# A change to a kernel

A Trainium2 kernel in raw Bass. Each change is traced through the code before it is run; then its result is given, and at the end why.

## The inputs

From the reference program:

~~~python
D_MODEL = 1024
BATCH = 1
SEQ = 256
DEPTH = 2
GRID_W = 64
CTX_LEN = 256
N_BRANCH = 3
BRANCH_W = 1024
Q_BLOCK = 128
EPS = 1e-6
ROPE_BASE = 10000.0
NEG_INF = -1e30
MLA_HEADS = 8
MLA_NOPE = 64
MLA_ROPE = 32
MLA_V = 128
MLA_Q_RANK = 384
MLA_KV_RANK = 256
DIFF_HEADS = 8
DIFF_HD = 64
DIFF_V = 2 * DIFF_HD
SWA_HEADS = 16
SWA_KV_HEADS = 4
SWA_GROUP = SWA_HEADS // SWA_KV_HEADS
SWA_HD = 64
WINDOW = 128
IN_SPLITS = (MLA_Q_RANK, MLA_KV_RANK, MLA_ROPE,
             DIFF_HEADS * 2 * DIFF_HD, DIFF_HEADS * 2 * DIFF_HD, DIFF_HEADS * DIFF_V,
             SWA_HEADS * SWA_HD, SWA_KV_HEADS * SWA_HD, SWA_KV_HEADS * SWA_HD,
             N_BRANCH * BRANCH_W, N_BRANCH * D_MODEL)
D_IN = sum(IN_SPLITS)
DEPTH_2 = 4
N_MIXERS = 3
CHUNK = 128
A_WIDTH = 2 * D_MODEL
A_GROUPS = 8
A_GROUP_DIM = A_WIDTH // A_GROUPS
HEAD_DIM = 128
B_HEADS = D_MODEL // HEAD_DIM
B_PATTERNS = ((128, 1), (512, 4), (2048, 16))
N_B_GROUPS = len(B_PATTERNS)
B_WIDTH = B_HEADS * HEAD_DIM
def setup_inputs(seed=0):
    out = dict(first_inputs(seed))
    for name, value in second_inputs(seed + 1).items():
        if name != "x":
            out[name + "_2"] = value
    return out
def setup_inputs(seed=0):
    import zlib
    import numpy as np
    out = dict(_drawn_inputs(seed))
    spreads = {}
    factors = {'b_mod': 3.304,
     'norm_g': 3.666,
     'mla_q_norm': 8.0,
     'mla_kv_norm': 8.0,
     'diff_subln': 6.383,
     'swa_sink': 8.0,
     'b_q_gain_2': 5.345,
     'b_k_gain_2': 6.35}
    for name, (base, spread) in spreads.items():
        noise = np.random.default_rng([zlib.crc32(name.encode()), seed]).standard_normal(out[name].shape)
        drawn = base * np.exp(spread * noise) if base else spread * noise
        out[name] = __import__('jax').numpy.asarray(drawn.astype(out[name].dtype))
    for name, factor in factors.items():
        out[name] = (out[name] * factor).astype(out[name].dtype)
    return out
~~~

## The kernel

This version passes the check below. Parts that the changes do not touch are left out, as marked.

~~~python
import math
from contextlib import ExitStack
import concourse.bass as bass
import numpy as np
from concourse import mybir
F32 = mybir.dt.float32
F32R = mybir.dt.float32r
ALU = mybir.AluOpType
ACT = mybir.ActivationFunctionType
AX_X = mybir.AxisListType.X
P = 128
D = 1024
KD = D // P
CTX_TILES = (0, 1)
LAT_TILES = (2, 3)
ALL_TILES = CTX_TILES + LAT_TILES
# ... lines 17 to 23 left out
OFF_SQ, OFF_SKV, OFF_Z, OFF_GM = 3744, 4768, 5280, 8352
SKV = SG * SD
BH = 8
NBG = 3
POOLS = (2, 4, 8, 16)
RAW_SLOTS = 5
# ... lines 30 to 37 stand in the diff
FIRST = 2
B_LAG = 3
# ... lines 40 to 48 left out
class Signals:
    def __init__(self, nc, ctx, known):
        self.nc, self.ctx, self.known = nc, ctx, known
        self.sems, self.count, self.seen = {}, {}, {}
    def sem(self, name):
        if name not in self.sems:
            self.sems[name] = self.ctx.enter_context(self.nc.semaphore(name))
        return self.sems[name]
    def up(self, name, key=None):
        self.count[name] = self.count.get(name, 0) + 1
        self.seen[name, key] = (name, self.count[name])
        return self.sem(name), 1
# ... lines 61 to 64 left out
    def at(self, name, key=None):
        if not self.known:
            return self.sem(name), 1
        other, value = self.known[name, key]
        if other == "emptied":
            return self.emptied(value)
        return self.sem(other), value
    def nth(self, name, n):
        return self.sem(name), n
# ... lines 74 to 80 left out
    def emptied(self, key):
        b, n = self.bank(key)
        return self.sem(f"bank{b}_emptied"), n
    def empties(self, key):
        return self.sem(f"bank{self.bank(key)[0]}_emptied"), 1
class Unit:
    def __init__(self, kind, key, tiles, left, src, rows, col, width, **more):
        self.kind, self.key, self.tiles, self.left, self.width = kind, key, tiles, left, width
        kt = rows // P
        self.chunks = [(src, k, min(KT, kt - k), col, width) for k in range(0, kt, KT)]
        self.kt = kt
        self.more = more
        self.at = []
        self.rider = None
        self.inner = []
        self.pfirst = self.plast = None
def plan():
    steps, chunks, to_split = [], [], []
    def modulation_unit(l, j):
        return Unit("mod", ("mod", l, j), (0,), ("cond",), ("w_mod", l), D, 512 * j, 512)
    def gemm(*args, rider=None, inner=(), **more):
        return place(Unit(*args, **more), rider, inner)
    def place(u, rider=None, inner=()):
        if rider:
            u.rider = modulation_unit(*rider)
        u.inner = [modulation_unit(*m) for m in inner]
        u.pfirst = len(to_split)
        for n, chunk in enumerate(u.chunks):
            if n == INNER:
                for m in u.inner:
                    m.at = list(range(len(chunks), len(chunks) + len(m.chunks)))
                    chunks.extend(m.chunks)
            u.at.append(len(chunks))
            if u.kind != "mod":
                to_split.append(len(chunks))
            chunks.append(chunk)
            if rider:
                u.rider.at.append(len(chunks))
                chunks.append(u.rider.chunks[n])
        u.plast = len(to_split) - 1
        steps.append(("gemm", u, None))
        modulation_due()
        if rider:
            owed.append(rider)
        return u
    def with_turn(before):
        n = max(n for n, step in enumerate(steps) if step[0] == "gemm")
        steps[n] = ("gemm", steps[n][1], before)
# ... lines 129 to 134 left out
    for l in (0, 1):
        qt = ALL_TILES if l == 0 else LAT_TILES
        w_in = ("w_in", l)
# ... lines 138 to 144 stand in the diff
            steps.append(("split_h", l, 0))
        else:
            steps.append(("norm", l, ALL_TILES))
# ... lines 148 to 151 left out
        gemm("mla_c", ("kvc", l), ALL_TILES, ("h", l), w_in, D, OFF_KV, KVR + ROT, off=QR,
             inner=((0, 1), (0, 3)) if l == 0 else ())
# ... lines 154 to 161 stand in the diff
            pend.append(gemm("mla_kv", ("ukv", l, j), ALL_TILES, ("ckv", l), ("mla_w_ukv", l), KVR, 384 * j, 384, j=j))
            if len(pend) > 1:
                with_turn(pend.pop(0))
            if j == 2:
                steps.append(("turn_c", l, "q", qt))
        for j in range(2):
# ... lines 168 to 173 stand in the diff
            riders = {("gm", 0, 0): (0, 4), ("t", 0, 0): (0, 5), ("t", 0, 1): (1, 0), ("z", 1, 1): (1, 1),
                      ("gm", 1, 0): (1, 2), ("t", 1, 0): (1, 3), ("t", 1, 1): (1, 4),
# ... lines 176 to 196 left out
        pend = []
# ... lines 198 to 216 left out
        pend = [gemm("swa_k", ("sk", l), ALL_TILES, ("h", l), w_in, D, OFF_SKV, SKV, name="sk")]
# ... lines 218 to 227 left out
        for j in range(2):
            if j and l:
# ... lines 230 to 236 stand in the diff
        steps.append(("turn_h2", i, 1))
# ... lines 238 to 240 left out
        if kind == 0:
# ... lines 242 to 247 stand in the diff
            steps.append(("a_mix", i, j))
# ... lines 249 to 257 left out
        elif kind == 1:
            src = ("b_w_in_2", j)
            pend = []
            for which in range(2):
                for g in range(NBG):
                    for q in range(2):
                        pend.append(gemm("b_qk", ("bqk", which, g, q), LAT_TILES, lay, src, D,
# ... lines 265 to 279 stand in the diff
                if q:
                    steps.append(("turn_h2", i + 1, 0))
                gemm("add", ("x2", i, q), LAT_TILES, ("by",), ("b_w_out_2", j), D, 512 * q, 512, j=q)
        else:
# ... lines 284 to 293 left out
            for q in range(2):
                if q:
# ... lines 296 to 302 stand in the diff
C_PART = {"q": ("qc", slice(0, QR), 0), "kv": ("kvc", slice(QR, QR + KVR), 4)}
# ... lines 304 to 316 left out
def program(nc, dram, out, known):
    ctx = ExitStack()
    with ctx:
        S = Signals(nc, ctx, known)
        steps, chunks, to_split = plan()
        units = [s[1] for s in steps if s[0] == "gemm"]
        top = [(nc.sbuf_base + 63) // 64 * 64]
        def place(name, shape, dt=F32, at=None):
            size = 4 * int(np.prod(shape[1:]))
            where = top[0] if at is None else at
            if at is None:
                top[0] += (size + 31) // 32 * 32
            return nc.alloc_sbuf_tensor_at(name, shape, dt, offset=where)
        X_AT = top[0]
        X = place("x", [P, 4, D])
        H_AT = top[0]
        HH = place("h_high", [P, KD, 512], F32R)
        HL = place("h_low", [P, KD, 512], F32R)
        RAW = place("w_raw", [P, RAW_SLOTS, KT, 512])
        WH_AT = top[0]
        WH = place("w_high_part", [P, PART_SLOTS, KT, 512], F32R)
        WL = place("w_low_part", [P, PART_SLOTS, KT, 512], F32R)
        MORE = place("w_raw_more", [P, 2 * PART_SLOTS, KT, 512], at=WH_AT)
        STG = place("stage", [P, 3072])
        PTS = place("probs_turned", [P, 1536])
        MODROW = PTS[:, 1024:1280]
        RT = place("rope_tmp", [P, 512])
        R = top[0]
# ... lines 345 to 363 left out
        MC = place("mla_c", [P, 4, QR + KVR + ROT], at=R + 3 * K16 + 20480)
        CH = place("c_high", [P, 5, 512], F32R, at=R + 3 * K16)
        CL = place("c_low", [P, 5, 512], F32R, at=R + 3 * K16 + 10240)
        XN = place("x_normed", [P, 4, D], at=R + 3 * K16)
# ... lines 368 to 373 left out
        JUNK = place("squares_junk", [P, 2, D], at=R)
        U = place("a_u", [P, 2, 2048], at=R)
        VV = place("a_v", [P, 2, 2048], at=R + K16)
        WIDEH = place("wide_high", [P, 16, 256], F32R, at=R + 2 * K16)
# ... lines 378 to 381 left out
        QTB = place("b_q_turned", [P, NBG, BH, 256], at=R)
        KTB = place("b_k_turned", [P, NBG, BH, 256], at=R + 24576)
# ... lines 384 to 391 left out
        IDENT = place("ident", [P, P])
        ONES = place("ones", [P, P])
        CSH = place("rope_hd", [P, 2, 2, 64])
        CSM = place("rope_mla", [P, 2, 2, 32])
        CSB = place("rope_b", [P, 2, 2, 32])
        SMASK = place("tril", [P, 1, P])
        VCOL = place("vec_cols", [P, NVEC])
# ... lines 399 to 402 left out
        UNUSED = place("table_results", [P, 32])
# ... lines 404 to 411 stand in the diff
        NSINK = place("neg_sink", [P, 2, SH])
        NM = place("neg_max", [P, 8, 2])
        LS = place("row_sums", [P, 2, 2, 16])
# ... lines 415 to 419 left out
        STAT = place("stats", [P, 3, 32])
        BST = place("b_stats", [P, 4, 3, 4])
# ... lines 422 to 424 left out
        banks = [ctx.enter_context(nc.psum_tensor(f"bank{b}", [P, 512], F32)) for b in range(8)]
        POOL = {"wide": (0, 1, 2, 3), "turn": (4, 5), "out": (6, 7), "turn4": (4, 5, 6, 7)}
# ... lines 427 to 430 left out
        def spare(n):
            return STG[:, 2048 + 512 * (n % 2):2560 + 512 * (n % 2)]
        def ps(key):
            return banks[S.bank(key)[0]]
# ... lines 435 to 438 left out
        def k_low(l, r, h, n, cols):
            if r == 2:
                return KL_K[:, h:h + n, cols]
            if l == 0:
                return KL_X[:, h:h + n, cols]
            return KL_Y[:, h:h + n, cols] if h < 4 else KL_ACC[:, h - 4:h - 4 + n, cols]
# ... lines 445 to 468 stand in the diff
            if n >= 4:
# ... lines 470 to 523 left out
        def parted(u, t):
            l, cols = u.key[1], slice(P * t, P * t + P)
# ... lines 526 to 541 left out
        def _(sp):
# ... lines 543 to 550 stand in the diff
                sp.dma_start(raw[:, 0:kt, 0:width], chunk_src(c)).then_inc(landed, 16)
            rows("c_ctx", dram["c_ctx"].rearrange("(k p) -> k p", p=P), 0, KD, 2)
            rows("c", dram["c"].rearrange("a (k p) -> (a k) p", p=P), KD, KD, 2)
            sp.dma_start(IDENT[:, :], dram["k_ident"]).then_inc(S.sem("ident_landed"), 16)
            for t in ALL_TILES:
                x = dram["ctx"] if t in CTX_TILES else dram["x"]
                sp.dma_start(X[:, t, :], x[0, P * (t % 2):P * (t % 2) + P, :]).then_inc(S.sem(f"x{t}_landed"), 16)
            for c in range(len(chunks)):
                weights(c)
            for t in LAT_TILES:
                for j in range(2):
                    sp.wait_ge(*S.at("x_updated", (5, t, j)))
                sp.dma_start(out[0, P * (t - 2):P * (t - 2) + P, :], X[:, t, :]).then_inc(S.sem("stored"), 16)
            sp.wait_ge(S.sem("stored"), 32)
        @block.gpsimd
        def _(pool):
            nc.gpsimd.memset(ONES[:, :], 1.0).then_inc(*S.up("ones"))
            def load(dst, src, name):
                pool.dma_start(dst, src).then_inc(S.sem(name), 16)
# ... lines 570 to 584 left out
            rows("c_scale", dram["c_scale_2"].rearrange("l (k p) -> (l k) p", p=P), VEC2["c_scale"], 16, 1)
            rows("b_q", dram["b_q_gain_2"].rearrange("l g p -> (l g) p"), VEC2["b_q"], 3, 1)
# ... lines 587 to 594 stand in the diff
                    load(LAMV[:, l, n, :], dram[name][l:l + 1, :].to_broadcast([P, 64]), "small_landed")
                load(SINK[:, l, :], dram["swa_sink"][l:l + 1, :].to_broadcast([P, SH]), "small_landed")
# ... lines 597 to 600 left out
            for m in range(2):
                pool.wait_ge(*S.filled(("s", 0, 1, ALL_TILES[-1], DH - 1, m)))
            pool.wait_ge(S.sem("acc_saved"), 16)
            load(ACC[:, :, :].rearrange("p t d -> p (t d)"), acc_spill, "acc_back")
            load_window(0, ALL_TILES)
            for h in (SH - 2, SH - 1):
                pool.wait_ge(*S.filled(("s", 0, 2, ALL_TILES[-1], h, 0)))
# ... lines 608 to 630 left out
            load(MT[:, :, 256:384], dram["k_pool"][:, P:256, P:256].rearrange("g p n -> p g n"), "pool_landed")
            load_spatial(1)
# ... lines 633 to 639 stand in the diff
            uses = [0] * 8
# ... lines 641 to 644 left out
            def take(pool, key):
                b = POOL[pool][turns[pool] % len(POOL[pool])]
                turns[pool] += 1
                if uses[b]:
                    pe.wait_ge(*S.nth(f"bank{b}_emptied", uses[b]))
# ... lines 650 to 654 left out
            def once(event):
                sem, value = event
                if (str(sem), value) not in waited:
                    waited.add((str(sem), value))
                    pe.wait_ge(sem, value)
# ... lines 660 to 662 left out
            def gemm(u, turned):
                open_banks = {}
                if u.kind == "mod":
                    l, j = u.key[1:]
                    for n in range(len(u.chunks)):
                        while late and late[0][0] <= n:
# ... lines 669 to 674 stand in the diff
                    while late and late[0][0] <= n:
                        turn(*late.pop(0)[1])
# ... lines 677 to 681 left out
                    if u.more.get("tail") and n in (1, 2):
                        l, r, qt = u.more["tail"]
                        done = len(items(l, r, qt))
                        if n == 1:
# ... lines 686 to 696 stand in the diff
                    for t in u.tiles:
# ... lines 698 to 713 left out
                        elif t == u.tiles[-1]:
                            mm.then_inc(*S.up("w_used", c))
                    if u.rider:
# ... lines 717 to 739 stand in the diff
                raw, landed = landing(c)
                pe.wait_ge(*landed)
                once(left_ready(u.left, k0))
                if pool == "wide":
                    once(S.at("banks_cleared"))
                if n == 0:
                    rider_bank[0] = take(pool, (u.key, 0))
                b = rider_bank[0]
                last = n == len(u.chunks) - 1
                for kk in range(KT):
                    for half in range(2):
                        a = 32 * (2 * kk + half)
                        mm = pe.matmul(banks[b][a:a + 2, 0:256], COND[:, k0 + kk, :],
                                       raw[:, kk, 256 * half:256 * half + 256], start=(n == 0), stop=last)
                if last:
                    mm.then_inc(*fills(b))
                    S.same("w_used", c, f"bank{b}_filled")
                else:
                    mm.then_inc(*S.up("w_used", c))
            def turn(key, parts, pool="turn", after=()):
                for event in after:
                    once(S.at(*event))
                b = take(pool, key)
                for src, col in parts:
                    p, m = src.shape
                    mm = pe.transpose(banks[b][0:m, col:col + p], src, IDENT[0:p, 0:p])
                mm.then_inc(*fills(b))
            def vectors():
                pe.wait_ge(S.sem("rows_landed"), 16 * 11)
                turn(("vec", 0), [(ROWS[0:NVEC, 0, :], 0)])
                turn(("vec", 1), [(ROWS[0:NVEC2, 1, :], 0)])
            def condition():
                pe.wait_ge(S.sem("cond_landed"), 32)
                pe.wait_ge(S.sem("ident_landed"), 16)
                turn("cond", [(ROWS[0:2 * KD, 2, :], 0)])
            def small():
                pass
            def modulation(l, j):
                if l or j > 3:
# ... lines 779 to 785 stand in the diff
                b = take(pool, ("turn", "mod", l, j))
                for f in range(4):
                    mm = pe.matmul(banks[b][:, 2 * f:2 * f + 2], MODROW[0:98, P * (f % 2):P * (f % 2) + P],
                                   SEL[0:98, f // 2, :], start=True, stop=True)
# ... lines 790 to 797 stand in the diff
                turn_late(half, h_pieces(l, half))
# ... lines 799 to 810 left out
                          [(("turn", "c", l, k), [(MC[:, t, P * k:P * k + P], P * t) for t in tiles], "turn4",
                            [("c_normed", (l, part))]) for k in C_PIECES[part]])
            def turn_qk(u):
                width, pieces = qk_parts(u)
# ... lines 815 to 1032 left out
        def _(act):
            prepared = [0]
            spares = [0]
# ... lines 1036 to 1038 left out
            def load_table(func):
                n = tables[0]
                tables[0] += 1
                nc.scalar.activation(UNUSED[:, n:n + 1], IDENT[:, 0:1], func)
            def link(ins):
                ins.then_inc(*S.up("scalar_step"))
                act.wait_ge(*S.nth("scalar_step", S.count["scalar_step"]))
            def prepare(upto):
                while prepared[0] < min(upto, len(to_split)):
                    n = prepared[0]
                    c = to_split[n]
# ... lines 1050 to 1056 stand in the diff
            def take_spare():
                n = spares[0]
                spares[0] += 1
                if n >= 2:
# ... lines 1061 to 1068 stand in the diff
                    turned = None
                if u.kind == "mod":
                    take_modulation(u.key)
                    return
                if u.inner:
                    for m in u.inner:
                        take_modulation(m.key)
                    split_h(0, 1)
                prepare(u.plast + (3 if u.rider else PART_SLOTS))
                for n, t in enumerate(u.tiles):
                    take_out(u, t)
                    if turned:
                        turn_piece(turned, n)
                if turned:
                    for n in range(len(u.tiles), len(turned.tiles)):
                        turn_piece(turned, n)
                if u.key in before_norm:
                    prepare(u.plast + PART_SLOTS + 1)
                if u.rider:
                    take_modulation(u.rider.key)
                    prepare(u.plast + PART_SLOTS)
                if u.key[0] == "z" and u.key[2:] == (0, 0):
                    load_table(ACT.Exp)
# ... lines 1092 to 1205 left out
            def vectors():
                for n, (dst, rows) in enumerate(((VCOL, NVEC), (VCOL2, NVEC2))):
                    act.wait_ge(*S.filled(("vec", n)))
                    nc.scalar.copy(dst[:, :], ps(("vec", n))[:, 0:rows]).then_inc(*S.empties(("vec", n)))
# ... lines 1210 to 1214 left out
            def small():
                act.wait_ge(*S.at("lam_sums"))
                link(nc.scalar.activation(LAMS[:, :, :], LAMS[:, :, :], ACT.Exp))
                S.same("lam_exp", None, "scalar_step")
            def modulation(l, j):
# ... lines 1220 to 1230 stand in the diff
                    else:
                        for j in range(2):
                            act.wait_ge(*S.at("x_updated", (l - 1, t, j)))
                    last = nc.scalar.activation(JUNK[:, t - 2, :], X[:, t, :], ACT.Square, accum_out=STAT[:, 0, t:t + 1])
                if l > 1:
                    last.then_inc(*S.up("squares", l))
                act.wait_ge(*S.at("variance", l))
                a, b = tiles[0], tiles[-1] + 1
                nc.scalar.activation(STAT[:, 1, a:b], STAT[:, 1, a:b], ACT.Sqrt).then_inc(*S.up("deviation", l))
                if l < 2:
                    act.wait_ge(*S.at("x_inverse", l))
                    for half in range(2):
                        cols = slice(512 * half, 512 * half + 512)
                        for t in CTX_TILES:
                            nc.scalar.activation(XN[:, t, cols], X[:, t, cols], ACT.Copy,
                                                 scale=STAT[:, 2, t:t + 1]).then_inc(*S.up("normed_ctx", (l, t, half)))
# ... lines 1247 to 1266 stand in the diff
                act.wait_ge(*S.filled(key))
                if scale is None:
# ... lines 1269 to 1271 left out
                ins.then_inc(*S.up("turned_high", key))
            def turn_h2(i, half):
                for k in (4 * half, 4 * half + 2):
                    key = ("turn", "h2", i, k // 2)
                    act.wait_ge(*S.filled(key))
                    for q in range(2):
                        col = VEC["gain2"] + KD * i + k + q
                        last = nc.scalar.activation(HH[:, k + q, 0:256], ps(key)[:, 256 * q:256 * q + 256],
                                                    ACT.Identity, scale=VCOL[:, col:col + 1])
                    last.then_inc(*S.up("turned_high", key))
                if half:
                    prepare(by_key[first_unit[i]].pfirst + 2 + PART_SLOTS)
            def mla_norm(l, part, tiles):
                unit, cols, at = C_PART[part]
# ... lines 1286 to 1348 left out
            def turned(l, r, todo, n):
# ... lines 1350 to 1356 left out
                nc.scalar.copy(PTS[:, 512 * slot:512 * slot + nk], ps(key)[:, 0:nk]).then_inc(*S.empties(key))
# ... lines 1358 to 1363 left out
            def head_norm(l, qt):
                load_table(ACT.Sqrt)
                act.wait_ge(*S.at("head_variance", l))
                nc.scalar.activation(STAT[:, 1, 8 * qt[0]:32], STAT[:, 1, 8 * qt[0]:32],
                                     ACT.Sqrt).then_inc(*S.up("head_deviation", l))
# ... lines 1369 to 1377 left out
            def turn_acc(l, qt, half):
# ... lines 1379 to 1381 left out
                for k in range(4 * half, 4 * half + 4):
# ... lines 1383 to 1389 stand in the diff
                        key = ("gate", l, s, j)
                        act.wait_ge(*S.filled(key))
                        nc.scalar.copy(gate(l, s, j), halves(ps(key)[:, :])).then_inc(*S.empties(key))
            def final_norm():
                act.wait_ge(*S.at("variance", "final"))
                nc.scalar.activation(STAT[:, 1, 2:4], STAT[:, 1, 2:4], ACT.Sqrt).then_inc(*S.up("deviation", "final"))
# ... lines 1396 to 1399 left out
            def spatial(i):
# ... lines 1401 to 1405 left out
            def a_norm(i):
                act.wait_ge(*S.at("a_variance", i))
                nc.scalar.activation(STAT[:, 1, 0:2], STAT[:, 1, 0:2], ACT.Sqrt).then_inc(*S.up("a_deviation", i))
            def a_mix(i, j):
                pass
            def turn_wide(i, q):
                for h in range(2):
                    k = 4 * q + 2 * h
                    key = ("turn", "wide", i, k // 2)
                    if i == 2:
                        act.wait_ge(*S.filled(key))
                        for n in range(2):
                            col = VEC2["c_scale"] + k + n
                            last = nc.scalar.activation(WIDEH[:, k + n, :], ps(key)[:, 256 * n:256 * n + 256],
                                                        ACT.Identity, scale=VCOL2[:, col:col + 1])
                        last.then_inc(*S.up("turned_high", key))
                    else:
                        high(key, WIDEH[:, k:k + 2, :], ps(key)[:, :].rearrange("p (k c) -> p k c", k=2))
            def b_attend():
                load_table(ACT.Exp)
                todo = [(t, h) for t in LAT_TILES for h in range(BH)]
# ... lines 1427 to 1439 stand in the diff
                        n = NBG * P * (t - 1)
# ... lines 1441 to 1462 left out
            todo = dict(gemm=gemm, vectors=vectors, condition=condition, modulation=modulation, norm=norm, small=small,
# ... lines 1464 to 1468 left out
                        spatial=spatial, a_norm=a_norm, a_mix=a_mix, turn_wide=turn_wide, b_attend=b_attend,
# ... lines 1470 to 1473 left out
        def _(dve):
            v = nc.vector
            prepared = [0]
            spares = [0]
            by_key = {u.key: u for u in units}
            modulated = set()
            def link(ins):
                ins.then_inc(*S.up("vector_step"))
                dve.wait_ge(*S.nth("vector_step", S.count["vector_step"]))
            def prepare(upto):
                while prepared[0] < min(upto, len(to_split)):
                    c = to_split[prepared[0]]
                    _, _, kt, _, width = chunks[c]
                    dve.wait_ge(*S.at("w_high", c))
# ... lines 1488 to 1494 stand in the diff
            def low(key, dst, src, hi, scale=None):
                dve.wait_ge(*S.at("turned_high", key))
# ... lines 1497 to 1517 left out
            def gemm(u, turned):
                if turned and turns_inside(u):
                    prepare(u.plast + PART_SLOTS - 1)
                    turn_qk(turned)
                    turned = None
                if u.kind == "mod":
                    return
                if u.inner:
                    for m in u.inner:
                        modulation(*m.key[1:])
                    split_h(0, 1)
                prepare(u.plast + (3 if u.rider else PART_SLOTS))
                for n, t in enumerate(u.tiles):
                    take_out(u, t)
                    if turned:
                        turn_piece(turned, n)
                if turned:
                    for n in range(len(u.tiles), len(turned.tiles)):
                        turn_piece(turned, n)
                if u.rider:
                    prepare(u.plast + PART_SLOTS)
                if u.key in before_norm:
                    prepare(u.plast + PART_SLOTS + 1)
            def take_out(u, t):
                for key in ((u.key, t),):
# ... lines 1543 to 1654 left out
                    elif kind in ("b_z", "c_z"):
                        y = YB[:, t - 2, cols] if kind == "b_z" else YC[:, t - 2, cols]
                        dve.wait_ge(*S.at("b_sigmoid" if kind == "b_z" else "c_sigmoid", key))
# ... lines 1658 to 1677 left out
            def vectors():
# ... lines 1679 to 1681 left out
                gain = VCOL[:, VEC["gain2"]:VEC["gain2"] + KD]
                v.tensor_tensor(gain, gain, VCOL[:, VEC["final_norm"]:VEC["final_norm"] + KD],
                                ALU.mult).then_inc(*S.up("final_gain"))
            def condition():
                for b in POOL["wide"][0:2]:
                    ins = v.memset(banks[b][:, :], 0.0)
                ins.then_inc(*S.up("banks_cleared"))
                dve.wait_ge(S.sem("ident_landed"), 16)
                for half in range(2):
                    ins = v.tensor_tensor(SEL[:, half, :], IDENT[:, 32 * half:32 * half + 2],
# ... lines 1692 to 1694 left out
                src = CCOL[:, :].rearrange("p (s k) -> p k s", s=2)
# ... lines 1696 to 1701 stand in the diff
                for l in range(2):
# ... lines 1703 to 1708 left out
                S.same("small_ready", None, "vector_step")
# ... lines 1710 to 1716 stand in the diff
                cols = MODV[:, l, 4 * j:4 * j + 4, :]
                v.tensor_tensor(cols, ps(key)[:, 0:8].rearrange("p (f s) -> p f s", s=2), bias,
# ... lines 1719 to 1738 left out
            def norm(l, tiles):
                deviation(l, tiles)
                if l < 2:
                    for half in range(2):
                        cols = slice(512 * half, 512 * half + 512)
# ... lines 1744 to 1752 left out
                    dve.wait_ge(*S.at("rstd", l))
# ... lines 1754 to 1782 stand in the diff
                    dve.wait_ge(*S.at("turned_high", key))
# ... lines 1784 to 1791 left out
            def mla_norm(l, part, tiles):
                _, cols, at = C_PART[part]
# ... lines 1794 to 1799 left out
                for t in tiles:
                    ins = v.tensor_scalar(MC[:, t, cols], MC[:, t, cols], STAT[:, 2, at + t:at + t + 1], None, ALU.mult)
                ins.then_inc(*S.up("c_normed", (l, part)))
# ... lines 1803 to 1809 stand in the diff
                    x = MC[:, t:t + 1, QR + KVR:]
                    link(rope(KR[:, t:t + 1, :], x, 1, ROT, CSM[:, 0, t - 2, :], CSM[:, 1, t - 2, :]))
# ... lines 1812 to 2147 left out
        dram = {name[3:-5]: nc.dram_tensor(name, a.shape, F32, kind="ExternalInput").ap() for name, a in arrays.items()}
        out = nc.dram_tensor("out_0_dram", (1, 256, D), F32, kind="ExternalOutput").ap()
        return nc, program(nc, dram, out, known)
    _, known = built(None)
    nc, _ = built(known)
    r = _run(nc, [arrays], core_ids=[0])
    return r.results[0]["out_0_dram"]
~~~

## The check

Each version is built for the chip and then run in the instruction-level simulator with its race detector on. The run must end, and the outputs must be finite and agree with the reference within bounds. A version can fail by a data race, a semaphore race, a deadlock, NaN or inf, wrong values, a read of memory that it has not written, or a refusal by the build. The simulator fills memory that was never written with NaN and refuses most reads of bytes that still belong to an earlier tile.

## Change 1, to the kernel above

~~~diff
--- before.py
+++ after.py
@@ -30,8 +30,7 @@
 PART_SLOTS = 4
 KT = 2
 INNER = 2
-FIRST_RAW = (0, 1, 2, 8, 9)
-FIRST_MORE = (3, 4, 7, 10, 5, 6, 11, 12)
+FIRST_LANDING = (0, 1, 2, 3, 5, 9, 6, 10, 4, 0, 1, 2, 3, 7, 11, 8, 12, 4)
 LAG = 3
 PV_LAG = LAG + 2
 PT_SLOTS = 3
@@ -138,7 +137,6 @@
         if l == 0:
             place(modulation_unit(0, 0))
             steps.append(("vectors",))
-            steps.append(("turn_h", l, 0))
             place(modulation_unit(0, 2))
             steps.append(("modulation", 0, 0))
             steps.append(("modulation", 0, 2))
@@ -154,8 +152,6 @@
         steps.append(("mla_norm", l, "kv", ALL_TILES))
         steps.append(("turn_c", l, "kv", ALL_TILES))
         gemm("mla_c", ("qc", l), qt, ("h", l), w_in, D, OFF_QC, QR, off=0)
-        if l == 0:
-            steps.append(("small",))
         steps.append(("mla_norm", l, "q", qt))
         pend = []
         for j in range(4):
@@ -168,6 +164,8 @@
             pend.append(gemm("mla_q", ("uq", l, j), qt, ("c", l), ("mla_w_uq", l), QR, 384 * j, 384, j=j))
             with_turn(pend.pop(0))
         steps.append(("attend_first", l, 0, qt))
+        if l == 0:
+            steps.append(("small",))
         gemm("z", ("z", l, 0, 0), qt, ("h", l), w_in, D, OFF_Z, 512, j=0, l=l, r=0, head=(l, 0, qt))
         with_turn(pend.pop(0))
         def finish(r):
@@ -230,7 +228,6 @@
                 steps.append(("mask_spatial", 0))
                 steps.append(("turn_h2", 0, 0))
             gemm("update", ("o", l, j), qt, ("acc", l), ("w_out", l), D, 512 * j, 512, j=j, l=l)
-    steps.append(("spatial", 0))
     for i in range(4):
         kind, j = i % 3, i // 3
         lay = ("h", 2 + i)
@@ -242,6 +239,8 @@
             src = ("a_w_in_2", j)
             for q in range(4):
                 gemm("a_v", ("av", i, q), LAT_TILES, lay, src, D, 2048 + 512 * q, 512, j=q, i=i)
+                if q == 1:
+                    steps.append(("spatial", i))
             steps.append(("a_norm", i))
             for q in range(4):
                 gemm("a_u", ("au", i, q), LAT_TILES, lay, src, D, 512 * q, 512, j=q)
@@ -265,15 +264,15 @@
                                          3072 * which + D * g + 512 * q, 512, which=which, g=g, q=q))
                         if len(pend) > 1:
                             with_turn(pend.pop(0))
+            for q in range(2):
+                gemm("b_z", ("bz", q), LAT_TILES, lay, src, D, 9216 + 512 * q, 512, j=q)
+                if pend:
+                    with_turn(pend.pop(0))
             for g in range(NBG):
                 for q in range(2):
+                    if (g, q) == (NBG - 1, 1):
+                        steps.append(("b_first",))
                     gemm("b_v", ("bv", g, q), LAT_TILES, lay, src, D, 6144 + D * g + 512 * q, 512, g=g, q=q)
-                    if pend:
-                        with_turn(pend.pop(0))
-            for q in range(2):
-                if q:
-                    steps.append(("b_first",))
-                gemm("b_z", ("bz", q), LAT_TILES, lay, src, D, 9216 + 512 * q, 512, j=q)
             steps.append(("b_attend",))
             steps.append(("turn_b",))
             for q in range(2):
@@ -296,7 +295,6 @@
                     steps.append(("mask_spatial", 3))
                     steps.append(("turn_h2", i + 1, 0))
                 gemm("add", ("x2", i, q), LAT_TILES, ("wide", i), ("c_w_out_2", j), 2048, 512 * q, 512, j=q)
-            steps.append(("spatial", 3))
     steps.append(("store",))
     return steps, chunks, to_split
 HEADS = {0: MH, 1: DH, 2: SH}
@@ -404,8 +402,8 @@
         MODV = place("mod_cols", [P, 2, 24, 2])
         HA = place("h_scale", [P, 2, KD, 2])
         KR = place("k_rot", [P, 4, ROT])
-        LAMV = place("lam_rows", [P, 2, 4, 64], at=R)
-        LAMP = place("lam_products", [P, 2, 2, 64], at=R + 2048)
+        LAMV = place("lam_rows", [P, 2, 4, 64], at=X_AT)
+        LAMP = place("lam_products", [P, 2, 2, 64], at=X_AT + 2048)
         LAMS = place("lam_sums", [P, 2, 2])
         NLAM = place("neg_lam", [P, 2])
         SINK = place("sink", [P, 2, SH])
@@ -445,24 +443,24 @@
         staged = [(s[1], t) for s in steps if s[0] == "gemm" and s[1].kind in
                   ("mla_q", "mla_kv", "rope", "swa_k", "b_qk") for t in s[1].tiles]
         stage_no = {(u.key, t): n for n, (u, t) in enumerate(staged)}
-        before_attention = {steps[n - 1 if steps[n - 1][0] == "gemm" else n - 2][1].key
-                            for n, step in enumerate(steps) if step[0] == "b_attend"}
         busy = [step for step in steps if step[0] not in ("modulation", "small")]
         before_norm = {before[1].key for before, step in zip(busy, busy[1:]) if before[0] == "gemm" and
                        step[0] in ("norm", "mla_norm")}
         def turns_inside(u):
             return len(u.chunks) >= 4
         part_of = {c: n for n, c in enumerate(to_split)}
-        extra = RAW_SLOTS + 2 * PART_SLOTS
+        first = len(FIRST_LANDING)
+        landed_in = list(FIRST_LANDING) + [(c - first) % RAW_SLOTS for c in range(first, len(chunks))]
+        last_in_part = [landed_in.index(RAW_SLOTS + n) for n in range(2 * PART_SLOTS)]
+        def landed_before(c):
+            same = [b for b in range(max(0, c - first), c) if landed_in[b] == landed_in[c]]
+            return same[-1] if same else None
         def landing(c):
-            if c in FIRST_RAW:
-                n = FIRST_RAW.index(c)
-                return RAW[:, n], (S.sem(f"w_landed{n}"), 16)
-            if c < extra:
-                n = FIRST_MORE.index(c)
-                return MORE[:, n], (S.sem(f"more_landed{n}"), 16)
-            n = (c - extra) % RAW_SLOTS
-            return RAW[:, n], (S.sem(f"w_landed{n}"), 16 * ((c - extra) // RAW_SLOTS + 2))
+            n = landed_in[c]
+            times = landed_in[:c + 1].count(n)
+            if n < RAW_SLOTS:
+                return RAW[:, n], (S.sem(f"w_landed{n}"), 16 * times)
+            return MORE[:, n - RAW_SLOTS], (S.sem(f"more_landed{n - RAW_SLOTS}"), 16 * times)
         first_unit = {0: ("av", 0, 0), 1: ("bqk", 0, 0, 0), 2: ("cx", 0), 3: ("av", 3, 0)}
         def stage_free(eng, key):
             n = stage_no[key]
@@ -543,8 +541,8 @@
             def rows(name, src, at, count, which):
                 sp.dma_start(ROWS[at:at + count, which, :], src).then_inc(S.sem("cond_landed"), 16)
             def weights(c):
-                if c >= extra:
-                    before = c - RAW_SLOTS if c >= extra + RAW_SLOTS else FIRST_RAW[c - extra]
+                before = landed_before(c)
+                if before is not None:
                     sp.wait_ge(*S.at("w_low" if before in part_of else "w_used", before))
                 _, _, kt, _, width = chunks[c]
                 raw, (landed, _) = landing(c)
@@ -587,8 +585,10 @@
             rows("b_k", dram["b_k_gain_2"].rearrange("l g p -> (l g) p"), VEC2["b_k"], 3, 1)
             pool.wait_ge(*S.at("w_low", to_split[1]))
             for n in range(2):
+                load(CSM[:, n, :, :], dram["k_rope_mla"][n].rearrange("(t p) f -> p t f", p=P), "rope_mla_landed")
+            pool.wait_ge(*S.at("w_low", to_split[9]))
+            for n in range(2):
                 load(CSH[:, n, :, :], dram["k_rope_hd"][n].rearrange("(t p) f -> p t f", p=P), "tables_landed")
-                load(CSM[:, n, :, :], dram["k_rope_mla"][n].rearrange("(t p) f -> p t f", p=P), "tables_landed")
                 load(CSB[:, n, :, :], dram["k_rope_b"][n].rearrange("(t p) f -> p t f", p=P), "tables_landed")
             for l in range(2):
                 for n, name in enumerate(("diff_lq1", "diff_lk1", "diff_lq2", "diff_lk2")):
@@ -633,7 +633,7 @@
             pool.wait_ge(*S.filled(("turn", "pool", 7)))
             load_gain(1)
             pool.wait_ge(S.sem("small_landed"), 16 * 10)
-            pool.wait_ge(S.sem("tables_landed"), 16 * 6)
+            pool.wait_ge(S.sem("tables_landed"), 16 * 4)
         @block.tensor
         def _(pe):
             turns = {p: 0 for p in POOL}
@@ -669,6 +669,8 @@
                             turn(*late.pop(0)[1])
                         if n == 1 and j:
                             select(0, 0, "wide")
+                        if n > 1 and j:
+                            turn(*h_pieces(0, 0, "turn")[n - 2])
                         ride(u, n, "wide")
                     return
                 for n, (src, k0, kt, col, width) in enumerate(u.chunks):
@@ -686,11 +688,8 @@
                             attend(l, r, qt, done, done + LAG)
                         else:
                             attend(l, r, qt, done + LAG, done + PV_LAG)
-                    if u.inner and n == 1:
-                        for m in range(len(u.inner[0].chunks)):
-                            ride(u.inner[0], m)
-                    if u.inner and n == INNER:
-                        second_scale(u.inner[1])
+                    if u.inner:
+                        inside_first(n, *u.inner)
                     c = u.at[n]
                     pe.wait_ge(*S.at("w_low", c))
                     slot = part_of[c] % PART_SLOTS
@@ -717,23 +716,25 @@
                         ride(u.rider, n)
                 if turned and not turns_inside(u):
                     turn_qk(turned)
-            def second_scale(scale):
-                select(0, 1, "turn")
-                pieces = h_pieces(0, 1)
-                for piece in pieces[0:2]:
-                    turn(*piece)
-                for n in range(len(scale.chunks)):
-                    ride(scale, n)
-                select(0, 3, "turn4")
-                keep_running("turn4", 6)
-                for piece in pieces[2:4]:
-                    turn(*piece)
-            def keep_running(pool, n):
-                b = POOL[pool][turns[pool] % len(POOL[pool])]
-                if uses[b]:
-                    pe.wait_ge(*S.nth(f"bank{b}_emptied", uses[b]))
-                for _ in range(n):
-                    pe.matmul(banks[b][:, 0:P], IDENT[:, :], IDENT[:, :], start=True, stop=True)
+            def inside_first(n, shift, scale):
+                first, second = h_pieces(0, 0, "turn"), h_pieces(0, 1, "turn")
+                if n == 0:
+                    ride(shift, 0)
+                    turn(*first[2])
+                    ride(shift, 1)
+                    turn(*first[3])
+                elif n == 1:
+                    ride(shift, 2)
+                    ride(shift, 3)
+                elif n == 2:
+                    select(0, 1, "turn")
+                    for piece in second[0:2]:
+                        turn(*piece)
+                    for m in range(len(scale.chunks)):
+                        ride(scale, m)
+                    select(0, 3, "out")
+                    for piece in h_pieces(0, 1, "out")[2:4]:
+                        turn(*piece)
             def ride(u, n, pool="out"):
                 c = u.at[n]
                 k0 = u.chunks[n][1]
@@ -779,7 +780,6 @@
                     select(l, j, "turn")
                 elif j == 2:
                     select(l, j, "wide")
-                    keep_running("wide", 7)
             def select(l, j, pool):
                 once(S.emptied((("mod", l, j), 0)))
                 once(S.at("selection"))
@@ -790,8 +790,8 @@
                 mm.then_inc(*fills(b))
             def norm(l, tiles):
                 pass
-            def h_pieces(l, half):
-                return [(("turn", "h", l, k), [(XN[:, t, P * k:P * k + P], P * t) for t in ALL_TILES], "turn4",
+            def h_pieces(l, half, pool="turn4"):
+                return [(("turn", "h", l, k), [(XN[:, t, P * k:P * k + P], P * t) for t in ALL_TILES], pool,
                          [("normed_ctx" if t in CTX_TILES else "normed", (l, t, half)) for t in ALL_TILES])
                         for k in range(4 * half, 4 * half + 4)]
             def turn_h(l, half):
@@ -1050,7 +1050,7 @@
                     _, _, kt, _, width = chunks[c]
                     raw, landed = landing(c)
                     act.wait_ge(*landed)
-                    act.wait_ge(*S.at("w_used", to_split[n - PART_SLOTS] if n >= PART_SLOTS else FIRST_MORE[n]))
+                    act.wait_ge(*S.at("w_used", to_split[n - PART_SLOTS] if n >= PART_SLOTS else last_in_part[n]))
                     nc.scalar.activation(WH[:, n % PART_SLOTS, 0:kt, 0:width], raw[:, 0:kt, 0:width],
                                          ACT.Copy).then_inc(*S.up("w_high", c))
                     prepared[0] += 1
@@ -1061,8 +1061,6 @@
                     act.wait_ge(*S.nth("spare_read", n - 1))
                 return spare(n)
             def gemm(u, turned):
-                if u.key in before_attention:
-                    load_table(ACT.Exp)
                 if turned and turns_inside(u):
                     prepare(u.plast + PART_SLOTS - 1)
                     turn_qk(turned)
@@ -1220,11 +1218,11 @@
                 pass
             def norm(l, tiles):
                 if l == 0:
+                    load_table(ACT.Sqrt)
                     for t in tiles:
                         act.wait_ge(S.sem(f"x{t}_landed"), 16)
                         last = nc.scalar.activation(XN[:, t, :], X[:, t, :], ACT.Square, accum_out=STAT[:, 0, t:t + 1])
                     last.then_inc(*S.up("squares", 0))
-                    load_table(ACT.Sqrt)
                 for t in tiles if l > 1 else ():
                     if l == 2:
                         act.wait_ge(*S.at("x_final", (t, 1)))
@@ -1247,20 +1245,25 @@
             def turn_h(l, half):
                 pass
             def split_h(l, half):
+                if l == 0:
+                    prepare(2 * half + 2)
                 for k in range(4 * half, 4 * half + 4):
-                    if l == 0 and k % 2 == 0:
-                        prepare(k // 2 + 1)
                     key = ("turn", "h", l, k)
                     if k % 4 == 0:
                         act.wait_ge(*S.at("h_affine", (l, half)))
                     dst = take_spare()
-                    if k % 2 == 0:
+                    if k % 4 == 0 or k % 2:
                         act.wait_ge(*S.filled(key))
                         for s in range(2):
-                            last = nc.scalar.activation(dst[:, 256 * s:256 * s + 256],
-                                                        ps(key)[:, 256 * s:256 * s + 256], ACT.Identity,
-                                                        scale=HA[:, l, k, s:s + 1], bias=MODV[:, l, k, s:s + 1])
-                        last.then_inc(*S.empties(key))
+                            cols = slice(256 * s, 256 * s + 256)
+                            last = nc.scalar.activation(dst[:, cols] if k % 2 else HH[:, k, cols], ps(key)[:, cols],
+                                                        ACT.Identity, scale=HA[:, l, k, s:s + 1],
+                                                        bias=MODV[:, l, k, s:s + 1])
+                        if k % 2:
+                            last.then_inc(*S.empties(key))
+                        else:
+                            last.then_inc(*S.up("turned_high", key))
+                            continue
                     act.wait_ge(*S.emptied(key))
                     nc.scalar.activation(HH[:, k, :], dst, ACT.Copy).then_inc(*S.up("turned_high", key))
             def high(key, dst, src, scale=None):
@@ -1383,7 +1386,15 @@
                     key = ("turn", "acc", l, k)
                     high(key, AH[:, k, a:512], ps(key)[:, a:512])
             def b_first():
-                pass
+                load_table(ACT.Exp)
+                for i in range(FIRST):
+                    b_exponential(i, LAT_TILES[0], i)
+            def b_exponential(i, t, h):
+                nk = NBG * P * (t - 1)
+                pr = STG[:, 768 * (i % 4):768 * (i % 4) + nk]
+                act.wait_ge(*S.at("b_neg_max", (t, h)))
+                nc.scalar.activation(pr, pr, ACT.Exp, bias=NM[:, i % 8, 0:1], scale=-1.0,
+                                     accum_out=LS[:, t % 2, 0, h:h + 1]).then_inc(*S.up("b_probs", (t, h)))
             def gates(l, kinds):
                 for s in kinds:
                     for j in range(2):
@@ -1427,13 +1438,8 @@
                 for i in range(len(todo) + B_LAG):
                     if i == 6:
                         prepare(by_key[("x2", 1, 0)].pfirst + PART_SLOTS)
-                    if i < len(todo):
-                        t, h = todo[i]
-                        nk = NBG * P * (t - 1)
-                        pr = STG[:, 768 * (i % 4):768 * (i % 4) + nk]
-                        act.wait_ge(*S.at("b_neg_max", (t, h)))
-                        nc.scalar.activation(pr, pr, ACT.Exp, bias=NM[:, i % 8, 0:1], scale=-1.0,
-                                             accum_out=LS[:, t % 2, 0, h:h + 1]).then_inc(*S.up("b_probs", (t, h)))
+                    if FIRST <= i < len(todo):
+                        b_exponential(i, *todo[i])
                     if i >= B_LAG:
                         n_item = i - B_LAG
                         t, h = todo[n_item]
@@ -1488,7 +1494,7 @@
                     s = prepared[0] % PART_SLOTS
                     raw, _ = landing(c)
                     if prepared[0] < PART_SLOTS:
-                        dve.wait_ge(*S.at("w_used", FIRST_MORE[PART_SLOTS + prepared[0]]))
+                        dve.wait_ge(*S.at("w_used", last_in_part[PART_SLOTS + prepared[0]]))
                     v.tensor_tensor(WL[:, s, 0:kt, 0:width], raw[:, 0:kt, 0:width],
                                     WH[:, s, 0:kt, 0:width].bitcast(F32), ALU.subtract).then_inc(*S.up("w_low", c))
                     prepared[0] += 1
@@ -1696,6 +1702,7 @@
                 v.tensor_tensor(COND[:, :, :], src, SIGC[:, :, :], ALU.mult).then_inc(*S.up("cond"))
             def small():
                 dve.wait_ge(S.sem("small_landed"), 16 * 10)
+                dve.wait_ge(S.sem("tables_landed"), 16 * 4)
                 link(v.tensor_tensor(LAMP[:, :, :, :], LAMV[:, :, 0::2, :], LAMV[:, :, 1::2, :], ALU.mult))
                 v.tensor_reduce(LAMS[:, :, :], LAMP[:, :, :, :], AX_X, ALU.add).then_inc(*S.up("lam_sums"))
                 dve.wait_ge(*S.at("lam_exp"))
@@ -1710,7 +1717,7 @@
             def modulation(l, j):
                 key = ("turn", "mod", l, j)
                 if (l, j) in ((0, 2), (0, 3)):
-                    prepare(j if j == 3 else 1)
+                    prepare(1 if j == 2 else 3)
                 dve.wait_ge(*S.filled(key))
                 f = VEC["b_mod"] + 24 * l + 4 * j
                 bias = VCOL[:, f:f + 4].unsqueeze(2).to_broadcast([P, 4, 2])
@@ -1754,29 +1761,33 @@
             def turn_h(l, half):
                 pass
             def split_h(l, half):
-                first = 4 * half
-                def affine(k):
+                def affine(k, dst):
                     key = ("turn", "h", l, k)
-                    n = spares[0] + k - first
-                    if n >= 2 and k >= 2:
+                    if k >= 2:
                         dve.wait_ge(*S.at("spare_read", ("turn", "h", l, k - 2)))
+                    else:
+                        dve.wait_ge(*S.nth("spare_read", spares[0] - 1)) if spares[0] > 1 else None
                     dve.wait_ge(*S.filled(key))
+                    if k % 4 == 0:
+                        dve.wait_ge(*S.at("turned_high", key))
                     for s in range(2):
-                        ins = v.tensor_scalar(spare(n)[:, 256 * s:256 * s + 256], ps(key)[:, 256 * s:256 * s + 256],
+                        ins = v.tensor_scalar(dst[:, 256 * s:256 * s + 256], ps(key)[:, 256 * s:256 * s + 256],
                                               HA[:, l, k, s:s + 1], MODV[:, l, k, s:s + 1], ALU.mult, ALU.add)
                     ins.then_inc(*S.empties(key))
                 dve.wait_ge(*S.at("h_affine", (l, half)))
-                affine(first + 1)
-                for k in range(first, first + 4):
-                    if l == 0 and k == first + 2:
-                        prepare(k // 2 + 1)
+                for k in range(4 * half, 4 * half + 4):
                     key = ("turn", "h", l, k)
+                    if k % 4 == 0:
+                        affine(k, spare(spares[0]))
+                        dve.wait_ge(*S.emptied(key))
                     dve.wait_ge(*S.at("turned_high", key))
-                    v.tensor_tensor(HL[:, k, :], spare(spares[0] + k - first), HH[:, k, :].bitcast(F32),
+                    v.tensor_tensor(HL[:, k, :], spare(spares[0]), HH[:, k, :].bitcast(F32),
                                     ALU.subtract).then_inc(*S.up("spare_read", key))
-                    if k == first + 1:
-                        affine(k + 2)
-                spares[0] += 4
+                    spares[0] += 1
+                    if k % 4 == 0:
+                        affine(k + 2, spare(spares[0] + 1))
+                        if l == 0:
+                            prepare(2 * half + 2)
             def turn_h2(i, half):
                 for k in (4 * half, 4 * half + 2):
                     key = ("turn", "h2", i, k // 2)
@@ -1803,7 +1814,7 @@
                 if part == "q":
                     return
                 if l == 0:
-                    dve.wait_ge(S.sem("tables_landed"), 16 * 6)
+                    dve.wait_ge(S.sem("rope_mla_landed"), 32)
                 for t in CTX_TILES:
                     v.tensor_copy(KR[:, t, :], MC[:, t, QR + KVR:])
                 for t in LAT_TILES:
~~~

### Trace

1. The hunks, in order.
- `FIRST_LANDING` (18 entries) replaces `FIRST_RAW`/`FIRST_MORE`.
- Plan: `("turn_h", 0, 0)` is removed. `("small",)` moves from after unit `qc` to after `("attend_first", 0, 0, qt)`. `spatial` moves into the `av` units. `b_z` moves before `b_v`, and `b_first` moves with it.
- `LAMV`/`LAMP` move from `at=R`/`R + 2048` to `at=X_AT`/`X_AT + 2048`.
- `landing` is rewritten; `landed_before` and `last_in_part` are new.
- SP: `weights` uses the new predecessor.
- Pool: `CSM` lands on `rope_mla_landed`. `CSH`, `CSB`, `LAMV` and `SINK` wait for `w_low` of `to_split[9]`.
- PE: h pieces go inside `mod(0,2)`; `inside_first`; banks 4,5 and 6,7.
- ACT/DVE: the prepare waits; `split_h` is shared differently; `b_exponential`; new semaphore counts.

2. Landing slots. With `KT` = 2 the chunks are: mod(0,0) 0-3, mod(0,2) 4-7, kvc 8-9, inner mod(0,1) 10-13, inner mod(0,3) 14-17, kvc 18-19, qc 20-23. The list gives chunk 8 to RAW 4, chunk 9 to RAW 0 again, and 10, 11, 12 to RAW 1, 2, 3. Chunk 13 takes MORE 2, 14 MORE 6, 15 MORE 3, 16 MORE 7, and 17 RAW 4. Chunk 18 takes (18-18)%5 = 0, so `landed_before(18)` = 9; chunk 22 takes slot 4, predecessor 17. The semaphore value is 16 times the use count: chunk 9 waits for 32 on `w_landed0`. SP waits for `w_low` or `w_used` of the predecessor, so increments of one semaphore do not overlap.

3. Does a split overwrite a MORE slot still holding a chunk? `last_in_part` = [4, 6, 13, 15, 5, 7, 14, 16]. WH slots 0-3 are MORE 0-3, whose only chunks are 4, 6, 13, 15; WL slots 0-3 are MORE 4-7, holding 5, 7, 14, 16. ACT and DVE wait for `w_used` of exactly those.

4. Can the earlier splits deadlock? In `split_h(0,0)` both engines do `prepare(2)`, which needs chunks 4-7 used and 8, 9 landed; PE finished mod(0,2) before. DVE `modulation(0,3)` does `prepare(3)`: this needs `w_high` of 18 from ACT's `prepare(4)`, which needs chunks 13 and 15 used. PE rides 10-17 before it waits for `w_low` of 18. Chunk 18 lands after `w_low` of 9, done at the end of DVE's first `k % 4 == 0` trip. No cycle appears.

5. PSUM banks. `first[0]` and `first[1]` use banks 4 and 5 inside mod(0,2). `first[2]` and `first[3]` wait in `take` for `bank{b}_emptied`. For k = 0, ACT reads the bank into `HH`, then DVE waits `S.at("turned_high", key)`, reads and empties. The Trainium skill's PSUM page says that ACT and DVE reads of one bank and quadrant collide; that wait separates them.

6. Spare slots. DVE: k = 0 uses `spare(0)`, then `affine(2, spare(2))`, the same columns, after `spare_read` of 0. ACT's k = 1 writes `spare(1)`. For k = 4 `affine` waits for `spare_read` of 2. ACT's `take_spare` counts every k, so numbering agrees. Closed.

7. Tables. `CSM` raises `rope_mla_landed` by 32 and DVE waits for 32. `CSH` and `CSB` raise `tables_landed` by 64; `small` now waits for `16 * 4`. Counts agree.

8. LAMV. `X_AT = top[0]` stands directly before `X = place("x", [P, 4, D])`. LAMV has 2·4·64·4 = 2048 bytes and LAMP 2·2·64·4 = 1024, so they cover X bytes 0-3071: columns 0-767 of context tile 0. Who else uses these bytes between the load and `small`?

9. X itself: the layer-0 norm copies X into `XN` before kvc, so the input copy is already consumed when the loads run. Yet layer 1 reads `X[:, t, cols]` for `CTX_TILES`, so X must be loaded again after LAMV or the residual is destroyed. The reload, if any, is left out.

10. `k_low` returns `KL_X[:, h:h + n, cols]` for layer 0 with r other than 2, while layer 1 uses `KL_Y` and `KL_ACC`. Its `place` line is left out. Eight heads of 512 float32 columns are 16384 bytes, exactly X's 4·1024·4. Layer 0 can borrow X, because its contents still exist in DRAM. `CH`/`CL` cover XN's place while ukv runs, so XN is not a candidate. That `KL_X` lies at `X_AT` is an inference, a strong one. Head 0 then covers bytes 0-2047 (LAMV) and head 1 bytes 2048-4095 (LAMP in its first half).

11. Times. to_split: kvc 0-3, qc 4-7, ukv j = 0 is 8, j = 1 is 9. DVE prepares up to `plast + 4` = 11 at qc, so `w_low` of index 9 fires before qc's outputs are taken. Pool then issues four table loads, eight LAMV loads and two SINK loads. DVE continues to ukv 0 and ukv 1; `with_turn` makes ukv 1 turn the keys of unit 0, heads 0 and 1; if these have low parts, `k_low` would put them into `KL_X[:, 0:2]`.

12. Which wait orders those LAMV DMA writes before the key writes? Formerly `small`, with `dve.wait_ge(S.sem("small_landed"), 16 * 10)`, stood before `mla_norm q` and the ukv units. It now stands after `attend_first`. Pool's own wait for `small_landed` is at its end and does not hold DVE. `rope_mla_landed` covers other DMAs, and by the skill's DMA page only a DMA's full completion count says its data landed. If those keys have low parts there, no printed line orders the two writers.

13. Later, DVE's `small` reads LAMV and writes LAMP at bytes 2048-3071 while PE's layer-0 r = 0 scores are only started: `attend_first` precedes, and unit z carries `head=(l, 0, qt)` for the first two. If PE reads low keys of head 1 there, those reads and this write have no printed order either. If `KL_X` were elsewhere, the X clobber of step 9 would depend on an unseen reload.

14. The rest, briefly. `b_exponential` covers i = 0, 1 in `b_first` and i from 2 in `b_attend`, each once, with the same `b_neg_max` wait. `spatial` and DVE's `b_first` are left out in part.

15. Forecast. Landing, splitting and the shared affine hold. The fault met first is the LAMV DMA into layer-0 key space with its completion wait moved past the key writes: two unordered writers of X bytes 0-2047, reported as a data race; wrong lambdas or keys would follow behind it. The residual doubt is the unseen place of `KL_X`, and whether the ukv keys have low parts.

Verdict before the run: it fails with a data race (chance of passing: 14 in 100).

### Result

The version read memory that it had not written, or went out of bounds.

~~~text
RuntimeError: Attempt to read data for psum tensor bank6 (id: 7) accessed memory that's partially uninitialized
~~~

## Trying a fix

The message names `bank6` and a read of it that is only partly written. `ride` writes just two rows in each quadrant, `banks[b][a:a + 2, 0:256]`, yet `MODROW[0:98, ...]` is used whole, so the left-out `take_modulation` likely copies rows 0 to 97. Before, `turn_h` sent the first four h pieces through `turn4`, filling banks 4 to 7 before any inner ride. The change sends them through `"turn"`, banks 4 and 5. `inside_first` then rides mod(0,1) in `bank6` and mod(0,3) in bank 7, both never written. `condition` clears only `POOL["wide"][0:2]`. A repair must write the gaps of both `out` banks before the rides. Clearing them in `condition` serves both and keeps the new pools; PE has already waited for `banks_cleared` in mod(0,0).

~~~diff
--- before.py
+++ after.py
@@ -1690,5 +1690,5 @@
                                 ALU.mult).then_inc(*S.up("final_gain"))
             def condition():
-                for b in POOL["wide"][0:2]:
+                for b in POOL["wide"][0:2] + POOL["out"]:
                     ins = v.memset(banks[b][:, :], 0.0)
                 ins.then_inc(*S.up("banks_cleared"))
~~~

All four rider banks start as zeros, and the count on `banks_cleared` stays one, after the last memset. PE meets that wait before either `out` bank is taken, and no `take` count changes. The bank message should go. Behind it may stand the hazard of steps 12 and 13: `LAMV` at `X_AT` likely shares bytes with the layer-0 low keys, and `small` now comes after the ukv units. That makes a second failure more likely than a pass. Chance of passing: 22 in 100.

The patched version passed the check.

The pass confirms that clearing banks 6 and 7 in `condition` cures the read, with the new pools and `inside_first` kept; the patched version was not run on a chip. It adds two memsets before `banks_cleared` and takes back no part of the change. The copy in `take_modulation` is left out, so that it reads rows 0 to 97 remains inferred from `MODROW[0:98, ...]`. "A repair must write the gaps" is too strong: rides in banks already filled whole, or a copy of written rows, could serve. The forecast second failure, resting on the left-out place of `KL_X`, did not come.

## Why change 1 failed

Under the check, a read of PSUM may take only elements that some instruction has written, and a matmul defines no more than its own output slice. The simulator's rule for memory that was never written decides the case.

What protected these lines before the change was an accident of order: full-height transposes happened to pass through both banks first. No printed line stated that the rides relied on it.

On a chip (not run) the Trainium skill's PSUM page says a bank keeps the previous kernel's data. `SEL` comes from identity columns, so finite leftovers are likely multiplied by zero, while NaN or inf would spread. Harm therefore depends on the leftovers.

The trace in hindsight. Step 5 stopped short. It is headed PSUM banks but followed only banks 4 and 5, asking whether ACT and DVE collide. Step 4 recorded "PE rides 10-17" without asking which bank these rides take or which rows they write. Neither step asked whether a bank that passed before still has defined contents.

Beside the move of the first h pieces from `turn4` to `turn`, three printed places pointed to the fault: the default `pool="out"` in `ride`, the two-row output slice beside `MODROW[0:98, ...]`, and the memset limited to `POOL["wide"][0:2]`.

Steps 12, 13 and 15 put a data race first, on an inferred address for `KL_X`. The patched version leaves the `LAMV` lines and the moved `small` unchanged, and its run with the race detector reported nothing there; so the race claim was not borne out. The landing numbers of steps 2 and 3 recount correctly. Step 1 is wrong that `b_first` moves with `b_z`: it leaves that loop and now stands before the last `b_v` unit.

To carry over. When a change moves full-bank writes or sparse outputs to another PSUM bank, or reorders them, list for each bank what has been written before each read, in rows and columns, and compare it with what the read takes; a sparse matmul output may have relied on the earlier write or a memset.
